# A change to a kernel

A Trainium2 kernel in raw Bass. Each change is traced through the code before it is run; then its result is given, and at the end why.

## The inputs

From the reference program:

~~~python
D_MODEL = 2048
BATCH = 1
SEQ = 256
DEPTH = 2
GRID_W = 64
CTX_LEN = 256
Q_BLOCK = 128
RET_CHUNK = 128
ROPE_THETA = 10000.0
EPS = 1e-6
A_WIDTH = D_MODEL // 2
A_HEADS = 8
A_HEAD_DIM = A_WIDTH // A_HEADS // 2
A_V_DIM = 2 * A_HEAD_DIM
A_QK_WIDTH = 2 * A_HEADS * A_HEAD_DIM
B_WIDTH = D_MODEL - A_WIDTH
B_HEADS = 4
B_V_DIM = B_WIDTH // B_HEADS
B_K_DIM = B_V_DIM // 2
B_QK_WIDTH = B_HEADS * B_K_DIM
EV_SIZES = (A_QK_WIDTH, A_QK_WIDTH, A_WIDTH, A_WIDTH, B_QK_WIDTH, B_QK_WIDTH, B_WIDTH, B_WIDTH)
EV_IN = sum(EV_SIZES)
EV_MIX = A_WIDTH + B_WIDTH
C_HEADS = 16
C_KV_HEADS = 4
C_GROUP = C_HEADS // C_KV_HEADS
C_HEAD_DIM = D_MODEL // C_HEADS
C_WIDTH = C_HEADS * C_HEAD_DIM
C_KV_WIDTH = C_KV_HEADS * C_HEAD_DIM
OD_SIZES = (C_WIDTH, C_KV_WIDTH, C_KV_WIDTH, C_WIDTH)
OD_IN = sum(OD_SIZES)
N_EVEN = (DEPTH + 1) // 2
N_ODD = DEPTH // 2
kernel_name = 'hybrid_diffattn_retention_gqa_dit'
_drawn_inputs = setup_inputs
def setup_inputs(seed: int = 0) -> dict:
    key = jax.random.key(seed)
    ks = jax.random.split(key, 20)
    f32 = jnp.float32
    nrm = lambda k, shape, s: jax.random.normal(k, shape, f32) * s
    heads = jnp.arange(B_HEADS, dtype=f32)
    base_decay = jnp.log(-jnp.log1p(-(2.0 ** (-5.0 - heads))))
    return {
        'x': nrm(ks[0], (BATCH, SEQ, D_MODEL), 1.0),
        'c': nrm(ks[1], (BATCH, D_MODEL), 1.0),
        'ctx': nrm(ks[2], (BATCH, CTX_LEN, D_MODEL), 1.0),
        'c_ctx': nrm(ks[3], (D_MODEL,), 1.0),
        'norm_g': 1.0 + nrm(ks[4], (DEPTH, D_MODEL), 0.02),
        'w_mod': nrm(ks[5], (DEPTH, D_MODEL, 3 * D_MODEL), D_MODEL ** -0.5),
        'b_mod': nrm(ks[6], (DEPTH, 3 * D_MODEL), 0.02),
        'ev_w_in': nrm(ks[7], (N_EVEN, D_MODEL, EV_IN), D_MODEL ** -0.5),
        'ev_w_out': nrm(ks[8], (N_EVEN, EV_MIX, D_MODEL), EV_MIX ** -0.5),
        'diff_lambda': nrm(ks[9], (N_EVEN, 4, A_HEAD_DIM), 0.1),
        'diff_subln': 1.0 + nrm(ks[10], (N_EVEN, A_V_DIM), 0.02),
        'ret_decay': base_decay + nrm(ks[11], (N_EVEN, 2, B_HEADS), 0.05),
        'ret_gn': 1.0 + nrm(ks[12], (N_EVEN, B_HEADS, B_V_DIM), 0.02),
        'od_w_in': nrm(ks[13], (N_ODD, D_MODEL, OD_IN), D_MODEL ** -0.5),
        'od_w_out': nrm(ks[14], (N_ODD, C_WIDTH, D_MODEL), C_WIDTH ** -0.5),
        'qk_norm': 1.0 + nrm(ks[15], (N_ODD, 2, C_HEAD_DIM), 0.02),
        'final_norm': 1.0 + nrm(ks[16], (D_MODEL,), 0.02),
    }
def setup_inputs(seed=0):
    import zlib
    import numpy as np
    out = dict(_drawn_inputs(seed))
    spreads = {}
    factors = {'norm_g': 3.996,
     'diff_lambda': 8.0,
     'diff_subln': 8.0,
     'ret_gn': 8.0,
     'qk_norm': 8.0,
     'final_norm': 2.895}
    for name, (base, spread) in spreads.items():
        noise = np.random.default_rng([zlib.crc32(name.encode()), seed]).standard_normal(out[name].shape)
        drawn = base * np.exp(spread * noise) if base else spread * noise
        out[name] = __import__('jax').numpy.asarray(drawn.astype(out[name].dtype))
    for name, factor in factors.items():
        out[name] = (out[name] * factor).astype(out[name].dtype)
    return out
~~~

## The kernel

This version passes the check below. Parts that the changes do not touch are left out, as marked.

~~~python
import math
from contextlib import ExitStack
import numpy as np
import concourse.bass as bass
from concourse import mybir
F32 = mybir.dt.float32
F32R = mybir.dt.float32r
ALU = mybir.AluOpType
ACT = mybir.ActivationFunctionType
AX_X = mybir.AxisListType.X
P = 128
D_MODEL = 2048
SEQ = 256
CTX = 256
T = SEQ + CTX
# ... lines 16 to 18 left out
KT = D_MODEL // P
NCH = KT // 2
CH = 2 * 512
A_HEADS, A_DIM = 8, 64
B_HEADS, B_DIM = 4, 128
# ... lines 24 to 32 left out
N_B = N_A + NCH * A_HEADS
N_O0 = N_B + 2 * NCH * B_HEADS
# ... lines 35 to 40 stand in the diff
S_END = 201
(R_S, R_LG, R_LAM, R_EXP2, R_PROD, R_NEG, R_SUM, R_REC, R_C2, R_SUB, R_EPS, R_RMS) = (
    0, 32, 40, 41, 43, 45, 47, 49, 51, 52, 53, 54)
R_END = 62
M_SCALE0, M_SHIFT0, M_GATE0, M_SCALE1, M_SHIFT1, M_GATE1 = (16 * i for i in range(6))
# ... lines 46 to 61 left out
def out_blocks():
    for i in range(8):
        first = i < 4
        yield (i, i % 4, range(EARLY) if first else range(EARLY, KT),
               EARLY // 2 * i if first else 4 * (EARLY // 2) + (KT - EARLY) // 2 * (i - 4))
def bass_hybrid_backbone(nc, x_t, w_mod, w_all, small_in, mats_in, trig_in,
                         dist_in, out):
    ctx = ExitStack()
    with ctx:
        def sb(name, shape, dt=F32):
            return ctx.enter_context(nc.sbuf_tensor(name, shape, dt))
        def sem(name):
            return ctx.enter_context(nc.semaphore(name))
# ... lines 75 to 79 left out
        act_hi = sb("act_hi", [P, KT, T], F32R)
        act_lo = sb("act_lo", [P, KT, T], F32R)
        stream = sb("stream", [P, KT, T])
# ... lines 83 to 86 left out
        qk = sb("qk", [P, 2, T])
# ... lines 88 to 90 left out
        prob = sb("prob", [P, 3, 512])
        tmp_o_at = nc.sbuf_base
        tmp_o = sb("tmp_o", [P, 2, 512])
        tmp_r = sb("tmp_r", [P, 2, 512])
        small = sb("small", [P, S_END])
        stat = sb("stat", [P, R_END])
        modv = sb("modv", [P, 2, 96])
# ... lines 98 to 102 left out
        pj = ctx.enter_context(nc.psum_tensor("pj", [P, 4, 512], F32))
        sa = ctx.enter_context(nc.psum_tensor("sa", [P, 512], F32))
        sc = ctx.enter_context(nc.psum_tensor("sc", [P, 512], F32))
        tr = ctx.enter_context(nc.psum_tensor("tr", [P, 512], F32))
# ... lines 107 to 109 left out
        normed = [tmp_r[:, 0, :], tmp_r[:, 1, :], kv[:, 0, :], kv[:, 1, :]]
        modulated = [tmp_o[:, 0, :], tmp_o[:, 1, :], qk[:, 0, :], qk[:, 1, :]]
        depth = len(normed)
        def st(c, n=1):
            return stat[:, c:c + n]
# ... lines 115 to 123 left out
        w_hi_done, w_lo_done, w_used = sem("w_hi_done"), sem("w_lo_done"), sem("w_used")
# ... lines 125 to 128 left out
        ss_sq, ss_add, ss_sum, ss_root, ss_rec, ss_spread, ss_inv = (
            sem("ss_sq"), sem("ss_add"), sem("ss_sum"), sem("ss_root"), sem("ss_rec"), sem("ss_spread"), sem("ss_inv"))
        h_norm, h_lat, h_ctx = sem("h_norm"), sem("h_lat"), sem("h_ctx")
        act_hi_done, act_lo_done = sem("act_hi_done"), sem("act_lo_done")
        scale_ready = sem("scale_ready")
        proj_done = [sem(f"proj_done{i}") for i in range(4)]
        bank_free = [sem(f"bank_free{i}") for i in range(4)]
        x1_lat = sem("x1_lat")
# ... lines 137 to 141 left out
        a_t, a_pt, a_o, a_sq, a_ss, a_root, a_inv, a_spread, a_y, a_out = (
            sem("a_t"), sem("a_pt"), sem("a_o"), sem("a_sq"), sem("a_ss"), sem("a_root"), sem("a_inv"),
            sem("a_spread"), sem("a_y"), sem("a_out"))
# ... lines 145 to 147 left out
        b_s, b_pt, b_o, b_ocopy, b_mean, b_xc, b_sq, b_var, b_root, b_inv, b_spread, b_y, b_out = (
            sem("b_s"), sem("b_pt"), sem("b_o"), sem("b_ocopy"), sem("b_mean"), sem("b_xc"), sem("b_sq"),
            sem("b_var"), sem("b_root"), sem("b_inv"), sem("b_spread"), sem("b_y"), sem("b_out"))
        cq_sq, cq_ss, cq_root, cq_inv, cq_spread, cq_n, cq_rot, cq_sin, cq_cos, cq_rope = (
            sem("cq_sq"), sem("cq_ss"), sem("cq_root"), sem("cq_inv"), sem("cq_spread"),
            sem("cq_n"), sem("cq_rot"), sem("cq_sin"), sem("cq_cos"), sem("cq_rope"))
        ck_sq, ck_ss, ck_root, ck_inv, ck_spread, ck_n, ck_rot, ck_sin, ck_cos, ck_rope = (
            sem("ck_sq"), sem("ck_ss"), sem("ck_root"), sem("ck_inv"), sem("ck_spread"),
# ... lines 156 to 163 left out
        def past(eng, s, value):
            if not isinstance(value, int) or value > 0:
# ... lines 166 to 171 stand in the diff
        def evacs_b(b, blk, t):
            return 8 + 2 * b + blk if t < 3 else 8
        def evacs_o0(i, t):
            return 16 + i if t < 3 else 8 + i
        def evacs_c(j, blk, t):
            return 24 + 3 * j + blk if t < 2 else (24 if t == 2 else 16) + 2 * j + blk
        def evacs_o1(i, t):
            return 36 + i if t < 2 else (32 if t == 2 else 24) + i
        def done_c(j, blk, t):
            return {0: 24 + 3 * j + blk, 1: 24 + 2 * j + blk, 2: 16 + 2 * j + blk}[t]
        def done_out(layer, i, t):
            return ((16, 16, 8), (36, 32, 24))[layer][t] + i
        @block.sync
        def _(sp):
# ... lines 186 to 236 left out
            for i, fb, kts, n0 in out_blocks():
# ... lines 238 to 241 left out
                if i < 4:
# ... lines 243 to 245 left out
                    else:
                        sp.wait_ge(bank_free[3], evacs_o0(i, 3))
                    sp.dma_start(aux[:, 0:4, :], x_t[4 * fb:4 * fb + 4].rearrange("k p t -> p k t")) \
                        .then_inc(xr_loaded, 16)
            sp.wait_ge(a_rope, A_HEADS)
            sp.dma_start(trig[:, :, :], trig_in[1]).then_inc(trig_loaded, 16)
            def body_c(j, first=False):
# ... lines 253 to 259 stand in the diff
            body_c(0, True)
            with sp.Fori(1, C_KV) as j:
                body_c(j)
            with sp.Fori(0, 7) as i:
                for c in range(AHEAD, WSLOTS + AHEAD):
                    load_w(N_O1 + WSLOTS * i + c, c)
# ... lines 266 to 272 left out
        def _(pe):
# ... lines 274 to 298 left out
            def project(n0, kt, ntiles, ncols, free_count, act_base=None, kts=range(KT), slot0=0):
                c, k2 = (kt - kts[0]) // 2, kt % 2
                slot, width = (slot0 + c) % WSLOTS, P * ntiles
                if k2 == 0:
                    pe.wait_ge(w_lo_done, n0 + c + 1)
                if act_base is not None:
                    pe.wait_ge(act_lo_done, act_base + kt + 1)
                for t in range(ntiles):
                    if kt == kts[0]:
                        past(pe, bank_free[t], free_count(t))
                    cols = slice(k2 * width + P * t, k2 * width + P * t + P)
                    acc = pj[:, t, 0:ncols]
                    wh, wl = w_hi[:, slot, cols], w_lo[:, slot, cols]
                    mm(acc, wh, act_hi[:, kt, 0:ncols], start=(kt == kts[0]), stop=False)
                    mm(acc, wh, act_lo[:, kt, 0:ncols], start=False, stop=False)
                    last = mm(acc, wl, act_hi[:, kt, 0:ncols], start=False, stop=(kt == kts[-1]))
                    if kt == kts[-1] and t < ntiles - 1:
                        last.then_inc(proj_done[t], 1)
                if k2 == 1:
                    last.then_inc(w_used, 1)
# ... lines 319 to 322 left out
            def token_sums(dst, tiles):
                for i, parts in enumerate(tiles):
# ... lines 325 to 332 stand in the diff
            def sum_mod(it):
                pe.wait_ge(m_lat, 2 * NCH * (it + 1))
                pe.wait_ge(m_ctx, 2 * NCH * (it + 1))
                for v in range(2):
                    for f in range(4):
                        last = mm(sa[:, 4 * v + f:4 * v + f + 1], m_acc[:, v, P * f:P * f + P], ones[:, 0:1],
# ... lines 339 to 345 left out
            def attend_a(a, s):
# ... lines 347 to 394 left out
                if s == 14:
                    pe.wait_ge(a_sq, a + 1)
                    pe.wait_ge(a_exp, 8 * a + 8)
                    token_sums(sc, [[tmp_r[:, 0, P * i:P * i + P]] for i in range(4)]).then_inc(a_ss, 1)
# ... lines 399 to 405 stand in the diff
                for i in range(4 if q < 2 else 2):
                    last = tp(tr[:, P * i:P * i + P], prob[:, 2, P * i:P * i + P], ident)
                last.then_inc(a_t, 1)
            def retain_b(b, s):
                if s == 0:
                    if isinstance(b, int) and b == 0:
# ... lines 412 to 414 left out
                    pe.wait_ge(bank_free[0], 8 + 2 * b + 2)
                    pe.wait_ge(bank_free[1], 8 + 2 * b + 1)
# ... lines 417 to 456 left out
                if s == 12:
                    pe.wait_ge(b_ocopy, 2 * b + 2)
                    pe.wait_ge(b_pt, 3 * b + 3)
                    for e in range(2):
                        last = mm(sa[:, :], ones, tmp_o[:, e, :], start=(e == 0), stop=(e == 1))
                    last.then_inc(b_mean, 1)
                if s == 16:
                    pe.wait_ge(b_sq, 2 * b + 2)
                    token_sums(sc, [[tmp_r[:, e, P * i:P * i + P] for e in range(2)] for i in range(4)]) \
# ... lines 466 to 472 stand in the diff
                    past(pe, c_exp, 8 * j)
                    token_sums(sa, [[tmp_o[:, i // 4, P * (i % 4):P * (i % 4) + P]] for i in range(8)]) \
# ... lines 475 to 481 stand in the diff
                        mm(bank[:, :], rot_c, qk[:, i, :], start=True, stop=True).then_inc(cq_rot, 1)
            def attend_c(j, s):
# ... lines 484 to 486 left out
                if s == 1:
                    pe.wait_ge(ck_sq, j + 1)
                    pe.wait_ge(m_out, 13 + j)
                    token_sums(sa, [[tmp_o[:, 0, P * i:P * i + P]] for i in range(4)]).then_inc(ck_ss, 1)
                    past(pe, c_out, 4 * j)
                    for i in range(4):
                        last = tp(ov[:, P * i:P * i + P], kv[:, 1, P * i:P * i + P], ident)
# ... lines 494 to 500 stand in the diff
                if s >= 11 and (s - 11) % 2 == 0 and (s - 11) // 2 < 8:
                    u = (s - 11) // 2
                    pe.wait_ge(c_p, 8 * j + u + 1)
                    past(pe, c_pt, 8 * j + u)
                    for i in range(4):
                        last = tp(tr[:, P * i:P * i + P], prob[:, u % 2, P * i:P * i + P], ident)
# ... lines 507 to 520 left out
                if s >= 15 and (s - 15) % 4 == 0 and (s - 15) // 4 < 4:
# ... lines 522 to 524 left out
                        pe.wait_ge(c_vtok, j + 1)
                    past(pe, c_out, 4 * j + g)
# ... lines 527 to 536 stand in the diff
                else:
                    for kt in (2 * c, 2 * c + 1):
                        project(n - c, kt, 4, T, lambda t: 0, 0, slot0=n - c)
                for g in range(MOD0_GROUPS):
                    if n == turn_at[g]:
                        spread_rows(g)
# ... lines 543 to 552 stand in the diff
                    attend_a(a, kt)
            body_a(1, 0)
            with pe.Fori(2, A_HEADS) as h:
                body_a(h, h - 1)
            def body_b(b, first=False):
                for s in range(2 * KT):
                    blk, kt = s // KT, s % KT
# ... lines 560 to 568 left out
            for i, fb, kts, n0 in out_blocks():
                for kt in kts:
                    project(N_O0 + n0, kt, 4, T, lambda t: evacs_o0(i, t), KT if i in (0, 4) else None, kts, n0)
                    if i < 4:
                        retain_b(B_HEADS - 1, EARLY * i + kt)
                if i == 3:
# ... lines 575 to 589 stand in the diff
            body_c(0, True)
            body_c(1)
            with pe.Fori(2, C_KV) as j:
# ... lines 593 to 604 stand in the diff
            act.wait_ge(consts_loaded, 32)
            f(st(R_S, 32), sm(S_C, 32), ACT.Silu).then_inc(s_whole, 1)
            act.wait_ge(s_whole, 1)
            act.wait_ge(zeroed, 2)
            f(vector_parts[:, :, 0:2], st(R_S, 32).rearrange("p (k v) -> p k v", v=2), ACT.Copy).then_inc(s_ready, 1)
# ... lines 610 to 623 stand in the diff
                f(w_hi[:, c % WSLOTS, 0:width], w_raw[:, c % WSLOTS, 0:width], ACT.Copy).then_inc(w_hi_done, 1)
            def loads(n, c):
# ... lines 626 to 648 stand in the diff
                    f(v_tok[:, :, 0:P], ov[:, :].rearrange("p (i d) -> p i d", i=4), ACT.Copy).then_inc(a_vtok, 1)
                if s == 1:
                    act.wait_ge(a_rope, a + 1)
                    for i in range(2):
                        f(op_hi[:, i, :], qk[:, i, :], ACT.Copy).then_inc(a_hi, 1)
                if s in (6, 8, 10, 12):
# ... lines 655 to 657 left out
                    f(pt[:, q // 2, 0:n, P * (q % 2):P * (q % 2) + P],
                      tr[:, 0:P * n].rearrange("p (i d) -> p i d", i=n), ACT.Copy).then_inc(a_pt, 1)
# ... lines 660 to 749 left out
            def evac_a(h):
                act.wait_ge(proj_done[1], h + 1)
                past(act, a_s, 8 * h)
                f(qk[:, 1, :], pj[:, 1, :], ACT.Copy).then_inc(bank_free[1], 1)
                act.wait_ge(w_used, N_A + NCH * (h + 1))
                f(stream[:, bass.ds(h, 1), :], pj[:, 3:4, :], ACT.Silu).then_inc(bank_free[3], 1)
            for n in range(AHEAD):
                split_hi(n, n)
            for n, (kind, what, c) in enumerate(prologue()):
                split_hi(n + AHEAD, n + AHEAD)
                k = n - FIRST_SQUARE
                if 0 <= k < KT:
                    act.wait_ge(x_loaded[k // 4], 16)
# ... lines 763 to 775 stand in the diff
                for kt in range(KT):
                    if kt % 2 == 0:
# ... lines 778 to 784 left out
            def body_b(b, first=False):
                n0 = N_B + 2 * NCH * b
                for s in range(2 * KT):
# ... lines 788 to 797 left out
                    if s == 2 * KT - 1:
                        act.wait_ge(proj_done[1], 8 + 2 * b + 2)
                        f(stream[:, bass.ds(2 * b + 8, 1), :], pj[:, 1:2, :], ACT.Copy).then_inc(bank_free[1], 1)
                        act.wait_ge(w_used, n0 + 2 * NCH)
                        f(stream[:, bass.ds(2 * b + 9, 1), :], pj[:, 2:3, :], ACT.Copy).then_inc(bank_free[2], 1)
                    if not first:
# ... lines 804 to 806 left out
            body_b(0, True)
# ... lines 808 to 822 stand in the diff
                    act.wait_ge(*((a_out, k + 1) if k < A_HEADS else (b_out, k - A_HEADS + 1)))
                    act_split(i, k, stream[:, k, :])
                else:
                    act.wait_ge(c_out, k + 1)
                    act_split(i, k, stream[:, k, SEQ:T])
            for k in range(4):
                o_hi(1, k, N_O0 - NCH)
            for i, fb, kts, n0 in out_blocks():
                for kt in kts:
                    if kt % 2 == 0:
                        c = n0 + (kt - kts[0]) // 2 + AHEAD
                        split_hi(N_O0 + c, c)
                    if i == 0 and kt + 4 < EARLY:
                        o_hi(1, kt + 4, N_O0 - NCH)
                    if i == 3 and kt >= EARLY - 4:
# ... lines 838 to 858 stand in the diff
                            else:
                                act.wait_ge(w_used, n0 + NCH)
                            f(stream[:, bass.ds(4 * j + t, 1), SEQ:T], pj[:, t:t + 1, 0:SEQ], ACT.Copy) \
                                .then_inc(bank_free[t], 1)
                    if s == KT + 4:
                        for t in range(4):
                            act.wait_ge(bank_free[t], evacs_c(j, 0, t) + 1)
# ... lines 866 to 871 stand in the diff
                            else:
                                act.wait_ge(w_used, n0 + 2 * NCH)
                            past(act, c_s, 8 * j)
                            f(qk[:, t // 2, SEQ * (t % 2):SEQ * (t % 2) + SEQ], pj[:, t, 0:SEQ], ACT.Copy) \
                                .then_inc(bank_free[t], 1)
                    if s == 3 * KT - 1:
                        act.wait_ge(w_used, n0 + 3 * NCH)
                        past(act, c_vt, j)
                        f(kv[:, 1, :], pj[:, 1, :], ACT.Copy).then_inc(bank_free[1], 1)
                    if not first:
# ... lines 882 to 884 left out
            body_c(1)
# ... lines 886 to 906 stand in the diff
            for k in range(KT):
# ... lines 908 to 920 stand in the diff
            def tt(out_, a, b, op):
                return ve.tensor_tensor(out_, a, b, op)
            ve.memset(st(R_EPS), EPS)
            ve.memset(prob[:, 1, :], 0.0).then_inc(zeroed, 1)
# ... lines 925 to 927 left out
            tt(st(R_PROD + 1, 1), sm(S_DL + 2), sm(S_DL + 3), ALU.mult).then_inc(setup_v, 1)
            ve.tensor_scalar(st(R_SUB), sm(S_SUBLN), 1.0 - LAMBDA_INIT, None, ALU.mult).then_inc(setup_v, 1)
            ve.wait_ge(zeroed, 1)
            def add_square(count, k, n):
                ve.wait_ge(ss_sq, count)
                past(ve, ss_add, count - 1)
                tt(prob[:, 1, 0:n], prob[:, 1, 0:n], tmp_r[:, k % 2, 0:n], ALU.add).then_inc(ss_add, 1)
            def mod0_out(g):
                col = (M_SCALE0, M_SHIFT0)[g % 2] + 4 * (g // 2)
# ... lines 937 to 941 left out
                if g % 2 == 1:
                    col = M_SCALE0 + 4 * (g // 2)
# ... lines 944 to 948 left out
            def copy_rows(g):
                ve.wait_ge(w_used, mod_end[g])
                past(ve, row_spread, g - 1)
                ve.tensor_copy(m_acc[0:4, g % 2, :], (tr, sa)[g % 2][0:4, :]).then_inc(row_copied, 1)
            def finish_scale(layer):
                c0 = M_SCALE1
                for v in range(2):
                    ve.scalar_tensor_tensor(modv[:, v, c0:c0 + 16], modv[:, v, c0:c0 + 16], 1.0,
                                            sm(S_G + 16 * layer, 16), ALU.add, ALU.mult).then_inc(scale_ready, 1)
                ve.wait_ge(scale_ready, 2 * PAIRS + 2)
            def split_lo(n, c, width=CH):
                ve.wait_ge(w_hi_done, n + 1)
                s = c % WSLOTS
# ... lines 962 to 984 stand in the diff
                if c == 0:
                    past(ve, m_sum, it)
                for k2 in range(2):
                    for v in range(vectors):
                        k = 2 * c + k2
                        src, coef, acc = m_raw[:, c % MSLOTS, 512 * k2:512 * k2 + 512], st(R_S + 2 * k + v), m_acc[:, v, :]
# ... lines 991 to 996 left out
            def mod_out(it, vectors=2):
                ve.wait_ge(m_sum, it + 1)
                for v in range(vectors):
                    last = ve.tensor_tensor(modv[:, v, bass.ds(4 * it + 4 * MOD0_GROUPS, 4)], sa[:, 4 * v:4 * v + 4],
# ... lines 1001 to 1006 left out
            def h_step(layer, k, first, last):
                if k == first:
# ... lines 1009 to 1015 stand in the diff
                        ve.wait_ge(a_hi, 2 * a + i + 1)
                        tt(op_lo[:, i, :], qk[:, i, :], op_hi[:, i, :].bitcast(F32), ALU.subtract) \
                            .then_inc(a_lo, 1)
                    if not (isinstance(a, int) and a == 0):
# ... lines 1020 to 1179 left out
            for n, (kind, what, c) in enumerate(prologue()):
# ... lines 1181 to 1194 left out
                if n in runs:
                    first, last = runs[n]
# ... lines 1197 to 1213 left out
            def body_b(b, first=False):
                n0 = N_B + 2 * NCH * b
                for s in range(2 * KT):
# ... lines 1217 to 1230 left out
                    if s == 2 * KT - 1:
                        ve.wait_ge(proj_done[0], 8 + 2 * b + 2)
                        ve.tensor_copy(kv[:, 1, :], pj[:, 0, :]).then_inc(bank_free[0], 1)
# ... lines 1234 to 1239 left out
            body_b(0, True)
            ve.wait_ge(dist_loaded, 16)
# ... lines 1242 to 1247 stand in the diff
                        ve.wait_ge(proj_done[t], done_out(layer, i, t) + 1)
                    else:
                        ve.wait_ge(w_used, (N_O0, N_O1)[layer] + block_end[i])
                    for v in range(n // 256):
                        cols = slice(256 * v, 256 * v + 256)
                        tile = stream[:, 4 * fb + t, cols]
                        old = aux[:, t, cols] if layer == 0 and i < 4 else tile
                        col = (M_GATE0, M_GATE1)[layer] + 4 * fb + t
                        ve.scalar_tensor_tensor(tile, pj[:, t, cols], modv[:, v, col:col + 1], old, ALU.mult,
# ... lines 1257 to 1263 stand in the diff
                ve.wait_ge(act_hi_done, n + 1)
                cols = slice(0, T) if i == 1 else slice(SEQ, T)
                width = T if i == 1 else SEQ
                tt(act_lo[:, k, 0:width], stream[:, k, cols], act_hi[:, k, 0:width].bitcast(F32), ALU.subtract) \
                    .then_inc(act_lo_done, 1)
            for k in range(4):
                o_lo(1, k)
            for i, fb, kts, n0 in out_blocks():
# ... lines 1272 to 1283 left out
                if i < 4:
                    ve.wait_ge(xr_loaded, 16 * (fb + 1))
                if i == 3:
                    ve.wait_ge(b_dc, B_HEADS)
                    ve.memset(prob[:, 1, :], 0.0).then_inc(zeroed, 1)
# ... lines 1289 to 1309 stand in the diff
                                .then_inc(bank_free[t], 1)
                    if s == 2 * KT - 1:
                        for t in (0, 2):
                            ve.wait_ge(proj_done[t], done_c(j, 1, t) + 1)
                            past(ve, c_s, 8 * j)
                            ve.tensor_copy(qk[:, t // 2, 0:SEQ], pj[:, t, 0:SEQ]).then_inc(bank_free[t], 1)
                    if s == 3 * KT - 1:
                        ve.wait_ge(proj_done[0], done_c(j, 2, 0) + 1)
                        ve.tensor_copy(kv[:, 0, :], pj[:, 0, :]).then_inc(bank_free[0], 1)
# ... lines 1319 to 1325 stand in the diff
            ve.tensor_scalar(sm(S_QK), sm(S_QK), C_DIM ** -0.5, None, ALU.mult).then_inc(setup_v, 1)
            ve.wait_ge(setup_v, 4)
            ve.wait_ge(trig_loaded, 32)
            body_c(0, True)
            body_c(1)
# ... lines 1331 to 1346 stand in the diff
                    ve.wait_ge(c_t, 8 * C_KV)
# ... lines 1348 to 1356 stand in the diff
                    .then_inc(out_ready, 1)
def _rotation(dim):
    axis, half = dim // 2, dim // 4
# ... lines 1360 to 1366 left out
def _angles(dim):
    axis, half = dim // 2, dim // 4
# ... lines 1369 to 1380 left out
def kernel(**inputs):
# ... lines 1382 to 1384 left out
    def chunks(w, blocks):
        cols = [np.concatenate([w[:, s:s + n] for s, n in b], 1) for b in blocks]
# ... lines 1387 to 1405 left out
    for n, (kind, what, c) in enumerate(prologue()):
        if kind == "mod":
            third = 1 - what % 2
            cols = 2048 * third + 512 * (what // 2)
# ... lines 1410 to 1419 left out
        for i, fb, kts, n0 in out_blocks():
# ... lines 1421 to 1450 left out
~~~

## The check

Each version is built for the chip and then run in the instruction-level simulator with its race detector on. The run must end, and the outputs must be finite and agree with the reference within bounds. A version can fail by a data race, a semaphore race, a deadlock, NaN or inf, wrong values, a read of memory that it has not written, or a refusal by the build. The simulator fills memory that was never written with NaN and refuses most reads of bytes that still belong to an earlier tile.

## Change 1, to the kernel above

~~~diff
--- before.py
+++ after.py
@@ -35,6 +35,9 @@
 N_C = N_O0 + NCH * 4
 N_O1 = N_C + 3 * NCH * C_KV
 N_END = N_O1 + NCH * 4
+LAT, CONTEXT = range(SEQ // P), range(SEQ // P, T // P)
+ADDED_LAT, ADDED_CTX = 2 * KT, 2 * KT + 4
+CTX_SUMS, CTX_SPREAD, CTX_INPUT = 4, 6, 12
 EARLY = 12
 S_C, S_G, S_B, S_SUBLN, S_DECAY, S_GN, S_QK, S_FN, S_DL = 0, 32, 64, 160, 161, 169, 177, 179, 195
 S_SEL = 199
@@ -166,6 +169,8 @@
                 eng.wait_ge(s, value)
         mod_end = {what: n + 1 for n, (kind, what, c) in enumerate(prologue()) if kind == "mod" and c == NCH - 1}
         runs = input_runs()
+        def normed_context(layer, k):
+            return 2 * KT * layer + k + 1
         turn_at = [mod_end[g] + (g < 3) for g in range(MOD0_GROUPS)]
         def evacs_a(h, t):
             return h
@@ -253,7 +258,7 @@
                 for c in range(3 * NCH):
                     load_w(N_C + 3 * NCH * j + c + AHEAD, c + AHEAD,
                            CH // 2 if 2 * NCH <= c + AHEAD < 3 * NCH else CH)
-                    if first and c >= NCH and c % 2 == 0:
+                    if first and NCH <= c and c % 2 == 0:
                         load_m_lat(12 + j, (c - NCH) // 2)
                     elif not first and c % 3 == 0:
                         load_m_lat(12 + j, c // 3)
@@ -325,8 +330,8 @@
                     for n, part in enumerate(parts):
                         last = mm(dst[:, i:i + 1], part, ones[:, 0:1], start=(n == 0), stop=(n == len(parts) - 1))
                 return last
-            def spread(banks, n):
-                for i in range(n):
+            def spread(banks, columns):
+                for i in columns:
                     last = tp(banks[i // 4][:, P * (i % 4):P * (i % 4) + P],
                               st(R_RMS + i).to_broadcast([P, P]), ident)
                 return last
@@ -399,7 +404,7 @@
                 if s == 15:
                     pe.wait_ge(a_inv, a + 1)
                     pe.wait_ge(a_pt, 4 * a + 4)
-                    spread([tr], 4).then_inc(a_spread, 1)
+                    spread([tr], range(4)).then_inc(a_spread, 1)
             def transposes_a(a, q):
                 pe.wait_ge(a_p, 4 * a + q + 1)
                 past(pe, a_pt, 4 * a + q)
@@ -466,7 +471,7 @@
                         .then_inc(b_var, 1)
                 if s == 18:
                     pe.wait_ge(b_inv, b + 1)
-                    spread([sc], 4).then_inc(b_spread, 1)
+                    spread([sc], range(4)).then_inc(b_spread, 1)
             def norm_q_c(j, s):
                 if s == 35:
                     pe.wait_ge(cq_sq, 2 * j + 2)
@@ -475,7 +480,9 @@
                         .then_inc(cq_ss, 1)
                 if s == 38:
                     pe.wait_ge(cq_inv, j + 1)
-                    spread([sa, sc], 8).then_inc(cq_spread, 1)
+                    if isinstance(j, int) and j == 0:
+                        pe.wait_ge(ss_inv, 3)
+                    spread([sa, sc], range(8)).then_inc(cq_spread, 1)
                 if s == 41:
                     pe.wait_ge(cq_n, 2 * j + 2)
                     for i, bank in enumerate((sa, sc)):
@@ -494,7 +501,7 @@
                     last.then_inc(c_vt, 1)
                 if s == 3:
                     pe.wait_ge(ck_inv, j + 1)
-                    spread([sa], 4).then_inc(ck_spread, 1)
+                    spread([sa], range(4)).then_inc(ck_spread, 1)
                 if s == 5:
                     pe.wait_ge(ck_n, j + 1)
                     mm(sc[:, 0:SEQ], rot_c, kv[:, 0, 0:SEQ], start=True, stop=True).then_inc(ck_rot, 1)
@@ -527,10 +534,12 @@
                     for i in range(4):
                         last = mm(ov[:, 0:SEQ], v_tok[:, i, 0:P], pt[:, g % 2, i, :], start=(i == 0), stop=(i == 3))
                     last.then_inc(c_o, 1)
-            def spread_inverse(i, n):
-                token_sums(sc, [[prob[:, 1, P * t:P * t + P]] for t in range(n // P)]).then_inc(ss_sum, 1)
+            def norm_sums(tiles):
+                token_sums(sc[:, tiles[0]:tiles[-1] + 1], [[prob[:, 1, P * t:P * t + P]] for t in tiles]) \
+                    .then_inc(ss_sum, 1)
+            def norm_spread(i, tiles):
                 pe.wait_ge(ss_rec, i + 1)
-                spread([sc], n // P).then_inc(ss_spread, 1)
+                spread([sc], tiles).then_inc(ss_spread, 1)
             for n, (kind, what, c) in enumerate(prologue()):
                 if kind == "mod":
                     mod_rows(what, c, n)
@@ -543,10 +552,9 @@
                 if n == FIRST_SQUARE + KT + 1:
                     pe.wait_ge(setup_a, 2)
                     pe.wait_ge(ss_add, KT)
-                    token_sums(sc, [[prob[:, 1, P * t:P * t + P]] for t in range(4)]).then_inc(ss_sum, 1)
+                    norm_sums(range(4))
                 if n == FIRST_SQUARE + KT + 2:
-                    pe.wait_ge(ss_rec, 1)
-                    spread([sc], 4).then_inc(ss_spread, 1)
+                    norm_spread(0, range(4))
             def body_a(h, a):
                 for kt in range(KT):
                     project(N_A + NCH * h, kt, 4, T, lambda t: evacs_a(h, t))
@@ -575,15 +583,22 @@
                     pe.wait_ge(b_xc, 2 * B_HEADS)
                     sum_mod(11)
             pe.wait_ge(m_out, 12)
-            pe.wait_ge(ss_add, 2 * KT)
+            pe.wait_ge(ss_add, ADDED_LAT)
             pe.wait_ge(b_y, 2 * B_HEADS)
-            spread_inverse(1, T)
+            norm_sums(LAT)
+            norm_spread(1, LAT)
             def body_c(j, first=False):
                 for s in range(3 * KT):
                     blk, kt = s // KT, s % KT
                     n0 = N_C + 3 * NCH * j + NCH * blk
                     project(n0, kt, 4 if blk < 2 else 2, SEQ if blk < 2 else T, lambda t: evacs_c(j, blk, t),
-                            2 * KT if first and blk == 0 else None)
+                            {0: 2 * KT, 2: 3 * KT}.get(blk) if first else None)
+                    if first and s == CTX_SUMS:
+                        pe.wait_ge(ss_add, ADDED_CTX)
+                        pe.wait_ge(ss_inv, 2)
+                        norm_sums(CONTEXT)
+                    if first and s == CTX_SPREAD:
+                        norm_spread(2, CONTEXT)
                     if not first:
                         attend_c(j - 1, s)
                     norm_q_c(j, s)
@@ -593,12 +608,13 @@
                 body_c(j)
             for i, fb, kts, n0 in out_blocks():
                 for kt in kts:
-                    project(N_O1 + n0, kt, 4, SEQ, lambda t: evacs_o1(i, t), 3 * KT if i in (0, 4) else None, kts,
+                    project(N_O1 + n0, kt, 4, SEQ, lambda t: evacs_o1(i, t), 4 * KT if i in (0, 4) else None, kts,
                             n0)
                     if i < 4:
                         attend_c(C_KV - 1, EARLY * i + kt)
-            pe.wait_ge(ss_add, 3 * KT)
-            spread_inverse(2, SEQ)
+            pe.wait_ge(ss_add, ADDED_CTX + KT)
+            norm_sums(LAT)
+            norm_spread(3, LAT)
         @block.scalar
         def _(act):
             f = act.activation
@@ -610,14 +626,16 @@
             act.wait_ge(setup_p, 1)
             f(st(R_EXP2, 2), sc[:, 0:2], ACT.Exp).then_inc(setup_a, 1)
             f(st(R_LG, 8), sm(S_DECAY, 8), ACT.Exp).then_inc(setup_a, 1)
-            def root_of_mean(i, n):
+            def root_of_mean(i, tiles):
                 act.wait_ge(ss_sum, i + 1)
                 act.wait_ge(setup_v, 2)
-                f(st(R_RMS, n // P), sc[:, 0:n // P], ACT.Sqrt, bias=st(R_EPS), scale=1.0 / D_MODEL) \
+                f(st(R_RMS + tiles[0], len(tiles)), sc[:, tiles[0]:tiles[-1] + 1], ACT.Sqrt, bias=st(R_EPS),
+                  scale=1.0 / D_MODEL) \
                     .then_inc(ss_root, 1)
-            def keep_inverse(i):
+            def keep_inverse(i, tiles):
                 act.wait_ge(ss_spread, i + 1)
-                f(prob[:, 2, :], sc[:, :], ACT.Copy).then_inc(ss_inv, 1)
+                cols = slice(P * tiles[0], P * tiles[-1] + P)
+                f(prob[:, 2, cols], sc[:, cols], ACT.Copy).then_inc(ss_inv, 1)
             def split_hi(n, c, width=CH):
                 past(act, w_used, n - WSLOTS + 1)
                 act.wait_ge(w_loaded[c % WSLOTS], loads(n, c))
@@ -626,23 +644,25 @@
                 return (n - c % WSLOTS) * (16 // WSLOTS) + 16
             def act_split(i, k, full):
                 f(act_hi[:, k, 0:full.shape[-1]], full, ACT.Copy).then_inc(act_hi_done, 1)
-            def h_half(layer, k):
-                i = KT * layer + k
+            def h_context(layer, k):
                 c_scale, c_shift = ((M_SCALE0, M_SHIFT0), (M_SCALE1, M_SHIFT1))[layer]
-                act.wait_ge(h_norm, i + 1)
+                act.wait_ge(h_norm, normed_context(layer, k))
                 act.wait_ge(scale_ready, 2 * (k // 4 + 1) if layer == 0 else 2 * PAIRS + 2)
-                past(act, act_lo_done, 2 * KT * layer + k - depth + 1)
+                past(act, act_lo_done, 3 * KT * layer + k - depth + 1)
                 f(modulated[k % depth][:, SEQ:T], normed[k % depth][:, SEQ:T], ACT.Identity,
                   bias=modv[:, 1, c_shift + k:c_shift + k + 1], scale=modv[:, 1, c_scale + k:c_scale + k + 1]) \
                     .then_inc(h_ctx, 1)
-            def h_step(layer, k, first, last):
+            def h_step(layer, k, first, last, cols):
                 if k == first:
-                    h_half(layer, k)
+                    h_context(layer, k)
                 if k < last:
-                    h_half(layer, k + 1)
+                    h_context(layer, k + 1)
                 act.wait_ge(h_ctx, KT * layer + k + 1)
                 act.wait_ge(h_lat, KT * layer + k + 1)
-                act_split(layer, k, modulated[k % depth])
+                f(act_hi[:, k, cols], modulated[k % depth][:, cols], ACT.Copy).then_inc(act_hi_done, 1)
+            def h_latents_hi(k):
+                act.wait_ge(h_lat, KT + k + 1)
+                f(act_hi[:, k, 0:SEQ], modulated[k % depth][:, 0:SEQ], ACT.Copy).then_inc(act_hi_done, 1)
             def attend_a(a, s):
                 if s == 0:
                     act.wait_ge(a_vt, a + 1)
@@ -763,13 +783,13 @@
                     past(act, ss_add, k - depth + 1)
                     f(normed[k % depth], stream[:, k, :], ACT.Square).then_inc(ss_sq, 1)
                 if n == FIRST_SQUARE + KT + 1:
-                    root_of_mean(0, T)
+                    root_of_mean(0, range(4))
                 if n == FIRST_SQUARE + KT + 2:
-                    keep_inverse(0)
+                    keep_inverse(0, range(4))
                 if n in runs:
                     first, last = runs[n]
                     for k in range(first, last + 1):
-                        h_step(0, k, first, last)
+                        h_step(0, k, first, last, slice(0, T))
             evac_a(0)
             def body_a(h, a):
                 n0 = N_A + NCH * h
@@ -808,15 +828,22 @@
             body_b(1)
             with act.Fori(2, B_HEADS) as b:
                 body_b(b)
-            def squares(i, fb, tiles, n):
+            def squares(layer, fb, added, n):
                 for t in range(4):
-                    if i == 1:
+                    if layer == 0:
                         act.wait_ge(x1_lat, 4 * (4 + fb) + t + 1)
-                    act.wait_ge(bank_free[t], (evacs_o0, evacs_o1)[i - 1](4 + fb, t) + 1)
-                    act.wait_ge(ss_add, tiles + t - 1)
-                    f(tmp_r[:, t % 2:t % 2 + 1, 0:n], tiles_of(tiles - KT * i, t, n), ACT.Square).then_inc(ss_sq, 1)
-            def tiles_of(first, t, n):
-                return stream[:, bass.ds(first + t, 1), 0:n]
+                    act.wait_ge(bank_free[t], (evacs_o0, evacs_o1)[layer](4 + fb, t) + 1)
+                    act.wait_ge(ss_add, added + t - 1)
+                    f(tmp_r[:, t % 2, 0:n], stream[:, 4 * fb + t, 0:n], ACT.Square).then_inc(ss_sq, 1)
+            def last_squares(half):
+                act.wait_ge(ss_add, 2 * KT - 4)
+                cols = (slice(0, SEQ), slice(SEQ, T))[half]
+                for t in range(4):
+                    if half == 0:
+                        act.wait_ge(x1_lat, 28 + t + 1)
+                    else:
+                        act.wait_ge(bank_free[t], evacs_o0(7, t) + 1)
+                    f(normed[t][:, cols], stream[:, KT - 4 + t, cols], ACT.Square).then_inc(ss_sq, 1)
             def o_hi(i, k, n_last):
                 act.wait_ge(w_used, n_last + k // 2 + 1)
                 if i == 1:
@@ -838,21 +865,31 @@
                         o_hi(1, kt + 4, N_O0 - NCH)
                     if i < 4:
                         retain_b(B_HEADS - 1, EARLY * i + kt)
-                if i >= 4:
-                    squares(1, fb, KT + 4 * fb, T)
-            root_of_mean(1, T)
-            keep_inverse(1)
+                if 4 <= i < 7:
+                    squares(0, fb, KT + 4 * fb, T)
+            last_squares(0)
+            root_of_mean(1, LAT)
+            keep_inverse(1, LAT)
             for k in range(4):
-                h_step(1, k, 0, KT - 1)
+                h_latents_hi(k)
+            last_squares(1)
             def body_c(j, first=False):
                 n0 = N_C + 3 * NCH * j
                 for s in range(3 * KT):
                     if first and s + 4 < KT:
-                        h_step(1, s + 4, 0, KT - 1)
+                        h_latents_hi(s + 4)
+                    if first and s == CTX_SUMS:
+                        root_of_mean(2, CONTEXT)
+                    if first and s == CTX_SPREAD:
+                        keep_inverse(2, CONTEXT)
+                    if first and CTX_INPUT <= s < CTX_INPUT + KT:
+                        h_step(1, s - CTX_INPUT, 0, KT - 1, slice(SEQ, T))
                     if s % 2 == 0:
                         c = s // 2 + AHEAD
                         split_hi(n0 + c, c, CH // 2 if 2 * NCH <= c < 3 * NCH else CH)
                     if s == KT - 1:
+                        if first:
+                            act.wait_ge(h_norm, normed_context(1, 3))
                         for t in (1, 3):
                             if t < 3:
                                 act.wait_ge(proj_done[t], done_c(j, 0, t) + 1)
@@ -866,6 +903,8 @@
                         gates = stream[:, bass.ds(4 * j, 4), SEQ:T]
                         f(gates, gates, ACT.Silu).then_inc(c_gate, 1)
                     if s == 2 * KT - 1:
+                        if first:
+                            act.wait_ge(act_lo_done, 4 * KT)
                         for t in (1, 3):
                             if t < 3:
                                 act.wait_ge(proj_done[t], done_c(j, 1, t) + 1)
@@ -886,21 +925,21 @@
             with act.Fori(2, C_KV) as j:
                 body_c(j)
             for k in range(4):
-                o_hi(3, k, N_O1 - NCH)
+                o_hi(4, k, N_O1 - NCH)
             for i, fb, kts, n0 in out_blocks():
                 for kt in kts:
                     if kt % 2 == 0 and n0 + (kt - kts[0]) // 2 + AHEAD < 4 * NCH:
                         c = n0 + (kt - kts[0]) // 2 + AHEAD
                         split_hi(N_O1 + c, c)
                     if i == 0 and kt + 4 < EARLY:
-                        o_hi(3, kt + 4, N_O1 - NCH)
+                        o_hi(4, kt + 4, N_O1 - NCH)
                     if i == 3 and kt >= EARLY - 4:
-                        o_hi(3, kt + 4, N_O1 - NCH)
+                        o_hi(4, kt + 4, N_O1 - NCH)
                     if i < 4:
                         attend_c(C_KV - 1, EARLY * i + kt)
                 if i >= 4:
-                    squares(2, fb, 2 * KT + 4 * fb, SEQ)
-            root_of_mean(2, SEQ)
+                    squares(1, fb, ADDED_CTX + 4 * fb, SEQ)
+            root_of_mean(3, LAT)
         @block.gpsimd
         def _(pool):
             pool.wait_ge(zeroed, 1)
@@ -908,13 +947,17 @@
                 pool.wait_ge(ss_sq, k + 1)
                 past(pool, ss_add, k)
                 pool.tensor_tensor(prob[:, 1, :], prob[:, 1, :], normed[k % depth], ALU.add).then_inc(ss_add, 1)
-            for layer in range(2):
-                pool.wait_ge(ss_inv, layer + 1)
+            pool.wait_ge(ss_inv, 1)
+            for k in range(KT):
+                past(pool, h_lat, k - depth + 1)
+                past(pool, h_ctx, k - depth + 1)
+                pool.tensor_tensor(normed[k % depth], stream[:, k, :], prob[:, 2, :], ALU.mult).then_inc(h_norm, 1)
+            for half, cols, read in ((0, slice(0, SEQ), h_lat), (1, slice(SEQ, T), h_ctx)):
+                pool.wait_ge(ss_inv, half + 2)
                 for k in range(KT):
-                    i = KT * layer + k
-                    past(pool, h_lat, i - depth + 1)
-                    past(pool, h_ctx, i - depth + 1)
-                    pool.tensor_tensor(normed[k % depth], stream[:, k, :], prob[:, 2, :], ALU.mult) \
+                    if k >= depth:
+                        pool.wait_ge(read, KT + k - depth + 1)
+                    pool.tensor_tensor(normed[k % depth][:, cols], stream[:, k, cols], prob[:, 2, cols], ALU.mult) \
                         .then_inc(h_norm, 1)
         @block.vector
         def _(ve):
@@ -962,23 +1005,18 @@
                 tt(w_lo[:, s, 0:width], w_raw[:, s, 0:width], w_hi[:, s, 0:width].bitcast(F32), ALU.subtract) \
                     .then_inc(w_lo_done, 1)
             def h_tile(layer, k):
-                i = KT * layer + k
                 c_scale, c_shift = ((M_SCALE0, M_SHIFT0), (M_SCALE1, M_SHIFT1))[layer]
-                past(ve, act_hi_done, act_count(layer, k) - depth + 1)
-                past(ve, act_lo_done, act_count(layer, k) - depth + 1)
-                ve.wait_ge(h_norm, i + 1)
+                past(ve, act_hi_done, 2 * KT * layer + k - depth + 1)
+                past(ve, act_lo_done, 2 * KT * layer + k - depth + 1)
+                ve.wait_ge(h_norm, KT * layer + k + 1)
                 if layer == 0:
                     ve.wait_ge(scale_ready, 2 * (k // 4 + 1))
                 ve.tensor_scalar(modulated[k % depth][:, 0:SEQ], normed[k % depth][:, 0:SEQ],
                                  modv[:, 0, c_scale + k:c_scale + k + 1], modv[:, 0, c_shift + k:c_shift + k + 1],
                                  ALU.mult, ALU.add).then_inc(h_lat, 1)
-            def act_count(layer, k):
-                return 2 * KT * layer + k
-            def h_lo(layer, k):
-                i = act_count(layer, k)
-                ve.wait_ge(act_hi_done, i + 1)
-                ve.wait_ge(h_ctx, KT * layer + k + 1)
-                tt(act_lo[:, k, :], modulated[k % depth], act_hi[:, k, :].bitcast(F32), ALU.subtract) \
+            def h_lo(k, cols, splits):
+                ve.wait_ge(act_hi_done, splits + 1)
+                tt(act_lo[:, k, cols], modulated[k % depth][:, cols], act_hi[:, k, cols].bitcast(F32), ALU.subtract) \
                     .then_inc(act_lo_done, 1)
             def mod_chunk(it, c, vectors=2):
                 ve.wait_ge(m_loaded[c % MSLOTS], (2 * NCH // 4) * 16 * it + 16 * (c // MSLOTS + 1))
@@ -1009,7 +1047,11 @@
                     h_tile(layer, k)
                 if k < last:
                     h_tile(layer, k + 1)
-                h_lo(layer, k)
+                if layer == 0:
+                    ve.wait_ge(h_ctx, k + 1)
+                    h_lo(k, slice(0, T), k)
+                else:
+                    h_lo(k, slice(0, SEQ), 2 * KT + k)
             def attend_a(a, s):
                 if s == 1:
                     for i in range(2):
@@ -1242,6 +1284,21 @@
             body_b(1)
             with ve.Fori(2, B_HEADS) as b:
                 body_b(b)
+            def last_half(half):
+                cols = (slice(0, SEQ), slice(SEQ, T))[half]
+                for t in range(4):
+                    if t < 3:
+                        ve.wait_ge(proj_done[t], done_out(0, 7, t) + 1)
+                    else:
+                        ve.wait_ge(w_used, N_O0 + block_end[7])
+                    tile, col = stream[:, KT - 4 + t, cols], M_GATE0 + KT - 4 + t
+                    ve.scalar_tensor_tensor(tile, pj[:, t, cols], modv[:, half, col:col + 1], tile, ALU.mult,
+                                            ALU.add).then_inc(bank_free[t] if half else x1_lat, 1)
+                for t in range(4):
+                    count = 2 * KT - 4 + 4 * half + t
+                    ve.wait_ge(ss_sq, count + 1)
+                    ve.wait_ge(ss_add, count)
+                    tt(prob[:, 1, cols], prob[:, 1, cols], normed[t][:, cols], ALU.add).then_inc(ss_add, 1)
             def residual(layer, i, fb, n):
                 for t in range(4):
                     if t < 3:
@@ -1257,7 +1314,7 @@
                                                 ALU.add).then_inc(x1_lat if v < n // 256 - 1 else bank_free[t], 1)
                 if i >= 4:
                     for t in range(4):
-                        add_square(KT * (layer + 1) + 4 * fb + t + 1, t, n)
+                        add_square((KT, ADDED_CTX)[layer] + 4 * fb + t + 1, t, n)
             block_end = {i: n0 + len(kts) // 2 for i, fb, kts, n0 in out_blocks()}
             def o_lo(i, k):
                 n = KT * i + k
@@ -1289,21 +1346,31 @@
                     ve.wait_ge(zeroed, 3)
                     mod_out(11)
                     ve.wait_ge(m_out, 12)
-                residual(0, i, fb, T)
-            finish_scale(1)
+                    finish_scale(1)
+                if i < 7:
+                    residual(0, i, fb, T)
+            last_half(0)
             ve.wait_ge(ss_root, 2)
-            ve.reciprocal(st(R_RMS, 4), st(R_RMS, 4)).then_inc(ss_rec, 1)
+            ve.reciprocal(st(R_RMS, 2), st(R_RMS, 2)).then_inc(ss_rec, 1)
             for k in range(4):
                 h_step(1, k, 0, KT - 1)
+            last_half(1)
             def body_c(j, first=False):
                 n0 = N_C + 3 * NCH * j
                 for s in range(3 * KT):
                     if first and s + 4 < KT:
                         h_step(1, s + 4, 0, KT - 1)
+                    if first and s == CTX_SUMS:
+                        ve.wait_ge(ss_root, 3)
+                        ve.reciprocal(st(R_RMS + CONTEXT[0], 2), st(R_RMS + CONTEXT[0], 2)).then_inc(ss_rec, 1)
+                    if first and CTX_INPUT <= s < CTX_INPUT + KT:
+                        h_lo(s - CTX_INPUT, slice(SEQ, T), 3 * KT + s - CTX_INPUT)
                     if s % 2 == 0:
                         c = s // 2 + AHEAD
                         split_lo(n0 + c, c, CH // 2 if 2 * NCH <= c < 3 * NCH else CH)
                     if s == KT - 1:
+                        if first:
+                            ve.wait_ge(h_norm, normed_context(1, 3))
                         for t in (0, 2):
                             ve.wait_ge(proj_done[t], done_c(j, 0, t) + 1)
                             ve.tensor_copy(stream[:, bass.ds(4 * j + t, 1), SEQ:T], pj[:, t:t + 1, 0:SEQ]) \
@@ -1319,7 +1386,7 @@
                     if not first:
                         attend_c(j - 1, s)
                     norm_q_c(j, s)
-                    if first and s >= KT and s % 4 == 1:
+                    if first and KT <= s and s % 4 == 0:
                         mod_chunk(12 + j, (s - KT) // 4, 1)
                     elif not first and s % 6 == 1:
                         mod_chunk(12 + j, s // 6, 1)
@@ -1331,16 +1398,16 @@
             with ve.Fori(2, C_KV) as j:
                 body_c(j)
             for k in range(4):
-                o_lo(3, k)
+                o_lo(4, k)
             for i, fb, kts, n0 in out_blocks():
                 for kt in kts:
                     c = n0 + (kt - kts[0]) // 2 + AHEAD
                     if kt % 2 == 0 and c < 4 * NCH:
                         split_lo(N_O1 + c, c)
                     if i == 0 and kt + 4 < EARLY:
-                        o_lo(3, kt + 4)
+                        o_lo(4, kt + 4)
                     if i == 3 and kt >= EARLY - 4:
-                        o_lo(3, kt + 4)
+                        o_lo(4, kt + 4)
                     if i < 4:
                         attend_c(C_KV - 1, EARLY * i + kt)
                 if i == 3:
@@ -1348,9 +1415,9 @@
                     ve.memset(prob[:, 1, :], 0.0).then_inc(zeroed, 1)
                     ve.wait_ge(zeroed, 4)
                 residual(1, i, fb, SEQ)
-            ve.wait_ge(ss_root, 3)
-            ve.reciprocal(st(R_RMS, SEQ // P), st(R_RMS, SEQ // P)).then_inc(ss_rec, 1)
-            ve.wait_ge(ss_spread, 3)
+            ve.wait_ge(ss_root, 4)
+            ve.reciprocal(st(R_RMS, 2), st(R_RMS, 2)).then_inc(ss_rec, 1)
+            ve.wait_ge(ss_spread, 4)
             for k in range(KT):
                 tile = stream[:, k, 0:SEQ]
                 ve.scalar_tensor_tensor(tile, tile, sm(S_FN + k), sc[:, 0:SEQ], ALU.mult, ALU.mult) \
~~~

### Trace

1. The diff in order.
- Constants: LAT = 0,1; CONTEXT = 2,3; ADDED_LAT = 32, ADDED_CTX = 36; steps 4, 6, 12.
- `normed_context` gives 32·layer+k+1.
- SP: condition reworded only.
- PE: `spread` takes column ranges. `norm_q_c` waits `ss_inv` 3. `norm_sums`/`norm_spread` touch `sc`, `prob[:,1]`, R_RMS. `body_c` gains context sums. act bases become 2KT, 3KT, 4KT.
- ACT: `root_of_mean`, `keep_inverse`, `h_context`, `h_latents_hi`, `last_squares`, and waits at s=15 and s=31.
- Pool: layer 1 is normalised in two halves of `normed`.
- DVE: `h_lo` by columns, `last_half`, `finish_scale(1)` moved into i==3, two reciprocals, waits, `mod_chunk` at s%4==0.
- Tail: counts shift to `o_hi(4)`, `o_lo(4)`, `ss_root` 4, `ss_spread` 4.

2. Do the `ss_sq`/`ss_add` counts meet? Layer 0 leaves 16. Blocks i=4,5,6 call `squares(0, fb, KT+4*fb)` and `add_square(16+4*fb+t+1)`, ending at 28. `last_half(0)` uses count 28..31, waits `ss_sq` 29..32, and reaches 32, which is ADDED_LAT. `last_half(1)` uses count 32..35 and reaches 36, which is ADDED_CTX. The final layer adds 16: `(KT, ADDED_CTX)[layer]+4*fb+t+1` gives 37..52, and PE waits 52. Each add waits for the previous one, so the accumulation in `prob[:,1]` is ordered.

3. `x1_lat`: seven residual calls give 28, and `last_half(0)` gives 29..32; ACT waits `28+t+1`. `bank_free[t]` is raised only by half 1, once per t, the same total as before; PE's `evacs_c(0,0,t)` of 24,24,24,16 is met. `block_end` is assigned after `last_half` is defined but before it is called.

4. May `last_squares` write all four `normed` tiles (`tmp_r`, `kv`)? It first waits `ss_add` 28. The DVE add of block 6 follows block 6's projection, which PE issued after every retention step; matmuls complete in program order, so PE readers of `kv` are finished, and `tmp_r` squares have been consumed. Half 0 writes columns 0:256 and half 1 writes 256:512. Pool's latent writes while half 1 runs are in 0:256 only. No overlap there.

5. `sc` in PSUM. `norm_sums(LAT)` writes columns 0,1; ACT reads `sc[:,0:2]` after `ss_sum` 2; DVE inverts after `ss_root` 2; PE spreads over 0:256 after `ss_rec` 2; ACT copies after `ss_spread` 2. Could the context sums collide with that copy in the bank? PE has `pe.wait_ge(ss_inv, 2)` before `norm_sums(CONTEXT)`. The slice `sc[:, 2:4]` with enumerate i=0,1 gives columns 2,3 from tokens 256:512. ACT writes R_RMS+2,3; the spread puts them at `sc[:,256:512]`. The next writer of `sc`, the s=38 spread, waits `ss_inv` 3. While PE reads `prob[:,1,0:256]`, DVE modifies 256:512 only. The clearing of written bits harms nothing, since no accumulation group is open in `sc`.

6. `h_norm`: Pool reaches 16, then 32 for latents, then 48 for context. `h_tile(1,k)` waits 17+k; `h_context(1,k)` waits 33+k. Slot reuse by Pool: k=4 latent waits `h_lat` 17, k=15 waits 28; context k=4 waits `h_ctx` 17. The columns are reused separately, and each has its own reader semaphore. For k<4, the earlier add readers are behind `ss_inv` 2 or 3, through `ss_add` 32 or 36.

7. `act_hi_done` and `act_lo_done`: 16 (layer 0), 32 (o input), 48 (latents), 64 (context). ACT's latents end at s=11 (k=15), and context starts at s=12, so the counts stay in order. DVE does `h_lo(k, lat, 32+k)`, waiting 33+k, then 48+k waiting 49+k. PE block 0 waits 33..48, block 2 waits 49..64, the output waits 65 and up, and `o_lo(4,k)` waits 65+k. `h_context(1,k)` waits `act_lo_done` 45+k: for k=4 that is 49, the first context subtraction, exactly the previous reader of `modulated[0]` context. For k=0..3 the last readers were layer 0's.

8. DVE dropped its `h_ctx` wait for layer 1. Is the context `modulated` ordered before `h_lo`? ACT's `h_step` waits `h_ctx` KT+k+1 before the copy that raises `act_hi_done`, and DVE waits that copy. Ordered through it.

9. Is there a cycle across engines?
- Start: DVE `h_step(1,3)` issues `h_tile(4)`, needing `act_hi_done` 33 and `h_norm` 21; ACT copies after `h_lat` 17..20. Both then move to half 1: DVE evacuates, ACT squares after `bank_free`, DVE adds.
- s=4: ACT's `h_latents_hi(8)` needs `h_lat` 25, made by DVE at s=3. ACT then waits `ss_sum` 3, given by PE after project 4, which needs `act_lo_done` 37, already made. DVE's `h_lo(8)` needs ACT's copy, which precedes ACT's root. DVE then waits `ss_root` 3.
- s=6: ACT waits `ss_spread` 3, PE waits `ss_rec` 3 from DVE's s=4. The weight chunk in use was split earlier, AHEAD being at least one, though its value is left out.
- s=12: ACT asks `h_norm` 33,34; Pool has finished latents and `ss_inv` 3 is in. At s=15, `h_context(4)` needs `h_norm` 37, which needs `h_ctx` 17, and `act_lo_done` 49 from DVE's s=12. At s=27, k=15 closes at 64.
- s=31: ACT waits 64, which DVE issued at s=27. No cycle is found.

10. Overwrites of still-needed data. At s=15 both evacuators write `stream[:,0..3,SEQ:T]`, which Pool reads as context k=0..3: both wait `h_norm` 36, that is k=3 done. Later heads write tiles 4..15 after all 48. At s=31 `qk` is overwritten: ACT takes columns 256:512 after `act_lo_done` 64; DVE takes 0:256, whose last ACT reader is before `act_hi_done` 48, and DVE waited 64 at s=27. `kv` is written at s=47, after block 2. What aliases `tmp_o_at` is left out, as are the `cq_sq` lines; both engines have passed count 64 before any step from s=32.

11. `act_hi[:,k,0:SEQ]` overwritten while the o projection reads? The copies follow `h_lat`, hence `ss_inv` 2, hence PE's sums issued after the last o matmul. Context columns, written from s=12, are not read by blocks 0 and 1 (0:256 only).

12. `finish_scale(1)` now follows `m_out` 12: `mod_out(11)` writes columns up to 4·11+32+3 = 79 if MOD0_GROUPS is 8, covering scale and shift. Its `scale_ready` wait precedes the latents. `mod_chunk` at s=16,20..44 has indices 0..7; SP loads them at c=8..22, immediately after the weight that DVE's split at the same s already needs. The index matches.

13. Tail: `ss_root` 4, `ss_rec` 4 (`norm_spread(3)` waits 4), `ss_spread` 4 all count four rounds; R_RMS 0,1 are rewritten by the root first. The new operands are column slices of buffers already used by these engines; Pool touches SBUF only.

14. Weighing: no count disagrees and no unordered access was found. The riskiest new access is the s=15 overwrite of `stream` context tiles beside Pool's delayed reads, closed by `wait_ge(h_norm, normed_context(1, 3))` on both engines; next is the context sum into `sc`, closed by `ss_inv` 2. Residual doubt lies in the left-out alias and `norm_q_c` lines. The forecast is a pass.

Verdict before the run: it passes the check (chance of passing: 88 in 100).

### Result

The version passed the check.

## Why change 1 passed

A near version failed with a data race:

~~~text
RaceCondition: Single-core race (core 0)
WRITE(qk) without proper synchronization with prior op READ(qk) which is DVE instruction #1223, but this WRITE is only synchronized with DVE instructions through #1219.
Prior Instruction I-11880 : DVE TensorTensor wait:S[act_hi_done]>=63 out=[dt.float32r@act_lo_set+7424:[[8192, 128], [1, 256]]] in=[dt.float32@qk_set+256:[[1024, 128], [1, 256]], dt.float32@act_hi_set+7424:[[8192, 128], [1, 256]]] op=AluOpType.subtract  update:S[act_lo_done]++1
[cut]
~~~

From that version to this one:

~~~diff
--- before.py
+++ after.py
@@ -904,4 +904,6 @@
                         f(gates, gates, ACT.Silu).then_inc(c_gate, 1)
                     if s == 2 * KT - 1:
+                        if first:
+                            act.wait_ge(act_lo_done, 4 * KT)
                         for t in (1, 3):
                             if t < 3:
~~~

The weak place is the end of block 1 in the first `body_c`. There ACT copies `pj` into `qk[:, t // 2, SEQ * (t % 2):...]` for t = 1 and 3, the context halves of `qk`. Those are also `modulated[2]` and `modulated[3]`, which DVE still reads in `h_lo(s - CTX_INPUT, slice(SEQ, T), ...)`.

The other waits do not order that read. PE's block 1 has no act base, so `proj_done` and `w_used` do not imply all the context subtractions. ACT's last `h_context`, k = 15, waits only for `act_lo_done` 60, which covers context k = 11. `act.wait_ge(act_lo_done, 4 * KT)` demands 64, all sixteen context subtractions.

The near version lacks exactly this wait. Its message names a DVE subtract waiting `act_hi_done` >= 63. That is 48 + k + 1, so k = 14. The offset 7424 = 14·512 + 256 agrees, and `qk_set+256` is the context half of `modulated[14 % 4]`, that is of `qk[:, 0, :]`. The cut message does not print the writer; it is likely ACT's t = 1 copy at s = 31. The deciding rule comes from the code's semaphore counts and the message: a write must be ordered after the other engine's last read.

On a chip. No chip run of this version is shown, and a pass in the simulator leaves that open.

The trace in hindsight. The forecast was right. Step 10 decided it: it saw `qk` overwritten at s=31 and closed it with "after `act_lo_done` 64"; the near run confirms that this wait is needed.

Step 7 is false: "For k=0..3 the last readers were layer 0's." `modulated[0]` and `modulated[1]` are `tmp_o`, which `retain_b` reads later in `mm(sa[:, :], ones, tmp_o[:, e, :]`. PE's `ss_sum` increment in `norm_sums(LAT)` orders those reads.

Step 14 ranked the s=15 overwrite of `stream` highest; the near run failed on `qk` instead, and dropping the s=15 waits is not run. The pass settles, for the simulator, the doubts about the `tmp_o_at` alias and the left-out `norm_q_c` lines. Step 9 leaned on the unprinted value of AHEAD, and step 12 on that of MOD0_GROUPS.

To carry over. When part of a stage is moved later and its staging tiles alias a projection's destination, compute the highest reader count that the overwriting engine has already waited for, and compare it with the count of the last reader in the same columns.
